# PEER routing in four groups: query projection, key scores and top-k pipelined across TensorE, ScalarE and VectorE

A Trainium2 kernel in raw Bass, reviewed for correctness before it was run.

## The reference

~~~python
import math
import jax
import jax.numpy as jnp
from jax import lax
import numpy as np
D_MODEL = 1024
BATCH = 1
SEQ = 256
DEPTH = 2
CHUNK = 64
Q_BLOCK = 128
NORM_EPS = 1e-6
DA_HEADS = 4
DA_HEAD_DIM = 64
DA_V_DIM = 2 * DA_HEAD_DIM
DA_WIDTH = DA_HEADS * DA_V_DIM
ROT_DIM = DA_HEAD_DIM // 4
ROPE_THETA = 500000.0
SSM_GROUP = 16
SSM_GROUPS = 16
SSM_WIDTH = SSM_GROUP * SSM_GROUPS
SSM_STATE = 64
RW_HEADS = 4
RW_HEAD_DIM = 64
RW_WIDTH = RW_HEADS * RW_HEAD_DIM
RW_DECAY_RANK = 32
RW_AAA_RANK = 32
RW_GATE_RANK = 64
RW_LN_EPS = 64e-5
MIX_WIDTH = DA_WIDTH + SSM_WIDTH + RW_WIDTH
DA_COLS = 3 * DA_WIDTH
RW_COLS = 3 * RW_WIDTH + RW_DECAY_RANK + RW_AAA_RANK + RW_GATE_RANK
IN_COLS = DA_COLS + SSM_WIDTH + RW_COLS
PEER_HEADS = 8
N_KEYS = 128
N_EXPERTS = N_KEYS * N_KEYS
PEER_KEY_DIM = 128
PEER_TOPK = 16
PEER_TOKEN_BLOCK = 128
kernel_name = 'hybrid_diffattn_s5_rwkv7_peer'
def rms_norm(x, g, eps=NORM_EPS):
    xf = x.astype(jnp.float32)
    y = xf * lax.rsqrt(jnp.mean(xf * xf, axis=-1, keepdims=True) + eps)
    return (y * g.astype(jnp.float32)).astype(x.dtype)
def partial_rope(t, cos, sin):
    half = ROT_DIM // 2
    c = cos[:, :, None, None, :].astype(t.dtype)
    s = sin[:, :, None, None, :].astype(t.dtype)
    r1, r2, rest = t[..., :half], t[..., half:ROT_DIM], t[..., ROT_DIM:]
    return jnp.concatenate([r1 * c - r2 * s, r2 * c + r1 * s, rest], axis=-1)
def diff_attention(cols, cos, sin, q_norm, k_norm, lam, subln, layer):
    bsz, seq, _ = cols.shape
    dt = cols.dtype
    q = cols[..., :DA_WIDTH].reshape(bsz, seq, DA_HEADS, 2, DA_HEAD_DIM)
    k = cols[..., DA_WIDTH:2 * DA_WIDTH].reshape(bsz, seq, DA_HEADS, 2, DA_HEAD_DIM)
    v = cols[..., 2 * DA_WIDTH:].reshape(bsz, seq, DA_HEADS, DA_V_DIM)
    q = partial_rope(rms_norm(q, q_norm), cos, sin)
    k = partial_rope(rms_norm(k, k_norm), cos, sin)
    lam_init = 0.8 - 0.6 * math.exp(-0.3 * layer)
    lf = lam.astype(jnp.float32)
    lam_full = jnp.exp(jnp.sum(lf[0] * lf[1])) - jnp.exp(jnp.sum(lf[2] * lf[3])) + lam_init
    scale = DA_HEAD_DIM ** -0.5
    outs = []
    for blk in range(seq // Q_BLOCK):
        q0 = blk * Q_BLOCK
        kv_end = q0 + Q_BLOCK
        s = jnp.einsum('bqhmd,bkhmd->bhmqk', q[:, q0:kv_end], k[:, :kv_end]).astype(jnp.float32) * scale
        q_chunk = (q0 + jnp.arange(Q_BLOCK)) // CHUNK
        k_chunk = jnp.arange(kv_end) // CHUNK
        s = jnp.where(k_chunk[None, :] <= q_chunk[:, None], s, -jnp.inf)
        p = jax.nn.softmax(s, axis=-1)
        a = p[:, :, 0] - lam_full * p[:, :, 1]
        outs.append(jnp.einsum('bhqk,bkhe->bqhe', a.astype(dt), v[:, :kv_end]))
    o = jnp.concatenate(outs, axis=1)
    o = rms_norm(o, subln) * (1.0 - lam_init)
    return o.reshape(bsz, seq, DA_WIDTH)
def _complex_affine_combine(e1, e2):
    a1r, a1i, b1r, b1i = e1
    a2r, a2i, b2r, b2i = e2
    ar = a2r * a1r - a2i * a1i
    ai = a2r * a1i + a2i * a1r
    br = a2r * b1r - a2i * b1i + b2r
    bi = a2r * b1i + a2i * b1r + b2i
    return (ar, ai, br, bi)
def s5_mixer(u, lam_re, lam_im, b_re, b_im, c_re, c_im, d_skip, log_dt, w_glu, b_glu, out_norm):
    bsz, seq, _ = u.shape
    f32 = jnp.float32
    uf = u.astype(f32).reshape(bsz, seq, SSM_GROUPS, SSM_GROUP)
    lr = jnp.minimum(lam_re.astype(f32), -1e-4)
    li = lam_im.astype(f32)
    step = jnp.exp(log_dt.astype(f32))[:, None]
    mag = jnp.exp(lr * step)
    abar_re = mag * jnp.cos(li * step)
    abar_im = mag * jnp.sin(li * step)
    den = lr * lr + li * li
    coef_re = ((abar_re - 1.0) * lr + abar_im * li) / den
    coef_im = (abar_im * lr - (abar_re - 1.0) * li) / den
    br, bi = b_re.astype(f32), b_im.astype(f32)
    bbar_re = coef_re[..., None] * br - coef_im[..., None] * bi
    bbar_im = coef_re[..., None] * bi + coef_im[..., None] * br
    bu_re = jnp.einsum('blgh,gph->lbgp', uf, bbar_re)
    bu_im = jnp.einsum('blgh,gph->lbgp', uf, bbar_im)
    a_re = jnp.broadcast_to(abar_re[None, None], (seq, 1, SSM_GROUPS, SSM_STATE))
    a_im = jnp.broadcast_to(abar_im[None, None], (seq, 1, SSM_GROUPS, SSM_STATE))
    _, _, xr, xi = lax.associative_scan(_complex_affine_combine, (a_re, a_im, bu_re, bu_im), axis=0)
    y = (jnp.einsum('lbgp,ghp->blgh', xr, c_re.astype(f32))
         - jnp.einsum('lbgp,ghp->blgh', xi, c_im.astype(f32))
         + d_skip.astype(f32) * uf)
    yg = jax.nn.gelu(y.reshape(bsz, seq, SSM_WIDTH), approximate=False)
    out = yg * jax.nn.sigmoid(yg @ w_glu.astype(f32) + b_glu.astype(f32))
    return rms_norm(out, out_norm).astype(u.dtype)
def rwkv7_mixer(cols, mu, decay_up, decay_w0, aaa_up, aaa_a0, gate_up, k_k, k_a, r_k, ln_w, ln_b):
    bsz, seq, _ = cols.shape
    f32 = jnp.float32
    c = cols.astype(f32)
    prev = jnp.pad(c, ((0, 0), (1, 0), (0, 0)))[:, :-1]
    c = c + (prev - c) * mu.astype(f32)
    o1, o2, o3 = RW_WIDTH, 2 * RW_WIDTH, 3 * RW_WIDTH
    o4, o5 = o3 + RW_DECAY_RANK, o3 + RW_DECAY_RANK + RW_AAA_RANK
    r, k, v = c[..., :o1], c[..., o1:o2], c[..., o2:o3]
    wd, ad, gd = c[..., o3:o4], c[..., o4:o5], c[..., o5:]
    w_log = -jax.nn.softplus(-(decay_w0.astype(f32) + jnp.tanh(wd) @ decay_up.astype(f32))) - 0.5
    decay = jnp.exp(-jnp.exp(w_log))
    a = jax.nn.sigmoid(aaa_a0.astype(f32) + ad @ aaa_up.astype(f32))
    g = jax.nn.sigmoid(gd) @ gate_up.astype(f32)
    heads = lambda t: t.reshape(bsz, seq, RW_HEADS, RW_HEAD_DIM)
    kk = heads(k * k_k.astype(f32))
    kk = kk / jnp.maximum(jnp.sqrt(jnp.sum(kk * kk, axis=-1, keepdims=True)), 1e-12)
    k = k * (1.0 + (a - 1.0) * k_a.astype(f32))
    r, k, v, decay, a = heads(r), heads(k), heads(v), heads(decay), heads(a)
    bvec = kk * a
    def step(S, inp):
        r_t, w_t, k_t, v_t, kk_t, b_t = inp
        sa = jnp.einsum('bhij,bhj->bhi', S, -kk_t)
        S = S * w_t[:, :, None, :] + sa[..., None] * b_t[:, :, None, :] + v_t[..., None] * k_t[:, :, None, :]
        return S, jnp.einsum('bhij,bhj->bhi', S, r_t)
    xs = tuple(jnp.moveaxis(t, 1, 0) for t in (r, decay, k, v, kk, bvec))
    S0 = jnp.zeros((bsz, RW_HEADS, RW_HEAD_DIM, RW_HEAD_DIM), f32)
    _, y = lax.scan(step, S0, xs)
    y = jnp.moveaxis(y, 0, 1)
    mean = jnp.mean(y, axis=-1, keepdims=True)
    var = jnp.mean(jnp.square(y - mean), axis=-1, keepdims=True)
    y = ((y - mean) * lax.rsqrt(var + RW_LN_EPS)).reshape(bsz, seq, RW_WIDTH)
    y = y * ln_w.astype(f32) + ln_b.astype(f32)
    bonus = jnp.sum(r * k * r_k.astype(f32), axis=-1, keepdims=True) * v
    y = y + bonus.reshape(bsz, seq, RW_WIDTH)
    return (y * g).astype(cols.dtype)
def peer_ffn(h, w_q, sub_keys, u_tab, v_tab):
    bsz, seq, dm = h.shape
    blocks = h.reshape(bsz * seq // PEER_TOKEN_BLOCK, PEER_TOKEN_BLOCK, dm)
    def block_fn(hb):
        q = (hb @ w_q).reshape(PEER_TOKEN_BLOCK, PEER_HEADS, 2, PEER_KEY_DIM)
        s = jnp.einsum('thmd,hmkd->thmk', q, sub_keys).astype(jnp.float32)
        top_s, top_i = lax.top_k(s, PEER_TOPK)
        cand_s = top_s[:, :, 0, :, None] + top_s[:, :, 1, None, :]
        cand_i = top_i[:, :, 0, :, None] * N_KEYS + top_i[:, :, 1, None, :]
        cand_s = cand_s.reshape(PEER_TOKEN_BLOCK, PEER_HEADS, PEER_TOPK * PEER_TOPK)
        cand_i = cand_i.reshape(PEER_TOKEN_BLOCK, PEER_HEADS, PEER_TOPK * PEER_TOPK)
        best_s, best_pos = lax.top_k(cand_s, PEER_TOPK)
        expert = jnp.take_along_axis(cand_i, best_pos, axis=-1)
        gate = jax.nn.softmax(best_s, axis=-1)
        u_sel = jnp.take(u_tab, expert, axis=0)
        act = jax.nn.gelu(jnp.einsum('thkd,td->thk', u_sel, hb).astype(jnp.float32), approximate=False)
        v_sel = jnp.take(v_tab, expert, axis=0)
        return jnp.einsum('thk,thkd->td', (gate * act).astype(hb.dtype), v_sel)
    return lax.map(block_fn, blocks).reshape(bsz, seq, dm)
def setup_inputs(seed: int = 0) -> dict:
    key = jax.random.key(seed)
    keys = list(jax.random.split(key, 48))
    f32 = jnp.float32
    def nxt():
        return keys.pop()
    def nrm(shape, scale):
        return jax.random.normal(nxt(), shape, f32) * scale
    def gain(shape):
        return 1.0 + nrm(shape, 0.02)
    x = nrm((BATCH, SEQ, D_MODEL), 1.0)
    offs = jax.random.randint(nxt(), (BATCH, 1), 0, 64, dtype=jnp.int32) * CHUNK
    positions = (offs + jnp.arange(SEQ, dtype=jnp.int32)[None, :]).astype(jnp.int32)
    n_idx = jnp.arange(SSM_STATE, dtype=f32)
    decay_base = jnp.tile(jnp.linspace(-6.0, -1.0, RW_HEAD_DIM, dtype=f32), RW_HEADS)
    return {
        'x': x,
        'positions': positions,
        'norm_mix': gain((DEPTH, D_MODEL)),
        'w_in': nrm((DEPTH, D_MODEL, IN_COLS), D_MODEL ** -0.5),
        'da_q_norm': gain((DEPTH, DA_HEADS, 2, DA_HEAD_DIM)),
        'da_k_norm': gain((DEPTH, DA_HEADS, 2, DA_HEAD_DIM)),
        'da_lambda': nrm((DEPTH, 4, DA_HEAD_DIM), 0.1),
        'da_subln': gain((DEPTH, DA_V_DIM)),
        'ssm_lambda_re': -0.5 + nrm((DEPTH, SSM_GROUPS, SSM_STATE), 0.01),
        'ssm_lambda_im': math.pi * n_idx + nrm((DEPTH, SSM_GROUPS, SSM_STATE), 0.01),
        'ssm_b_re': nrm((DEPTH, SSM_GROUPS, SSM_STATE, SSM_GROUP), (2 * SSM_GROUP) ** -0.5),
        'ssm_b_im': nrm((DEPTH, SSM_GROUPS, SSM_STATE, SSM_GROUP), (2 * SSM_GROUP) ** -0.5),
        'ssm_c_re': nrm((DEPTH, SSM_GROUPS, SSM_GROUP, SSM_STATE), (2 * SSM_STATE) ** -0.5),
        'ssm_c_im': nrm((DEPTH, SSM_GROUPS, SSM_GROUP, SSM_STATE), (2 * SSM_STATE) ** -0.5),
        'ssm_d': nrm((DEPTH, SSM_GROUPS, SSM_GROUP), 1.0),
        'ssm_log_dt': jax.random.uniform(nxt(), (DEPTH, SSM_GROUPS), f32, math.log(1e-3), math.log(1e-1)),
        'ssm_w_glu': nrm((DEPTH, SSM_WIDTH, SSM_WIDTH), SSM_WIDTH ** -0.5),
        'ssm_b_glu': nrm((DEPTH, SSM_WIDTH), 0.02),
        'ssm_out_norm': gain((DEPTH, SSM_WIDTH)),
        'rw_mu': jax.random.uniform(nxt(), (DEPTH, RW_COLS), f32, 0.0, 1.0),
        'rw_decay_up': nrm((DEPTH, RW_DECAY_RANK, RW_WIDTH), 0.1),
        'rw_decay_w0': decay_base + nrm((DEPTH, RW_WIDTH), 0.1),
        'rw_aaa_up': nrm((DEPTH, RW_AAA_RANK, RW_WIDTH), 0.1),
        'rw_aaa_a0': nrm((DEPTH, RW_WIDTH), 0.1),
        'rw_gate_up': nrm((DEPTH, RW_GATE_RANK, RW_WIDTH), RW_GATE_RANK ** -0.5),
        'rw_k_k': 0.85 + nrm((DEPTH, RW_WIDTH), 0.02),
        'rw_k_a': gain((DEPTH, RW_WIDTH)),
        'rw_r_k': nrm((DEPTH, RW_HEADS, RW_HEAD_DIM), 0.1),
        'rw_ln_w': gain((DEPTH, RW_WIDTH)),
        'rw_ln_b': nrm((DEPTH, RW_WIDTH), 0.02),
        'w_out': nrm((DEPTH, MIX_WIDTH, D_MODEL), MIX_WIDTH ** -0.5),
        'norm_ffn': gain((DEPTH, D_MODEL)),
        'peer_w_q': nrm((DEPTH, D_MODEL, PEER_HEADS * 2 * PEER_KEY_DIM), D_MODEL ** -0.5),
        'peer_sub_keys': nrm((DEPTH, PEER_HEADS, 2, N_KEYS, PEER_KEY_DIM), PEER_KEY_DIM ** -0.5),
        'peer_u': nrm((DEPTH, N_EXPERTS, D_MODEL), D_MODEL ** -0.5),
        'peer_v': nrm((DEPTH, N_EXPERTS, D_MODEL), PEER_TOPK ** -0.5),
    }
def reference(x, positions, norm_mix, w_in, da_q_norm, da_k_norm, da_lambda, da_subln,
              ssm_lambda_re, ssm_lambda_im, ssm_b_re, ssm_b_im, ssm_c_re, ssm_c_im, ssm_d,
              ssm_log_dt, ssm_w_glu, ssm_b_glu, ssm_out_norm, rw_mu, rw_decay_up, rw_decay_w0,
              rw_aaa_up, rw_aaa_a0, rw_gate_up, rw_k_k, rw_k_a, rw_r_k, rw_ln_w, rw_ln_b,
              w_out, norm_ffn, peer_w_q, peer_sub_keys, peer_u, peer_v):
    inv_freq = ROPE_THETA ** (-jnp.arange(0, ROT_DIM, 2, dtype=jnp.float32) / ROT_DIM)
    ang = positions.astype(jnp.float32)[..., None] * inv_freq
    cos, sin = jnp.cos(ang), jnp.sin(ang)
    for l in range(DEPTH):
        h = rms_norm(x, norm_mix[l])
        cols = h @ w_in[l]
        cols_a = cols[..., :DA_COLS]
        cols_b = cols[..., DA_COLS:DA_COLS + SSM_WIDTH]
        cols_c = cols[..., DA_COLS + SSM_WIDTH:]
        y_a = diff_attention(cols_a, cos, sin, da_q_norm[l], da_k_norm[l], da_lambda[l], da_subln[l], l)
        y_b = s5_mixer(cols_b, ssm_lambda_re[l], ssm_lambda_im[l], ssm_b_re[l], ssm_b_im[l],
                       ssm_c_re[l], ssm_c_im[l], ssm_d[l], ssm_log_dt[l], ssm_w_glu[l],
                       ssm_b_glu[l], ssm_out_norm[l])
        y_c = rwkv7_mixer(cols_c, rw_mu[l], rw_decay_up[l], rw_decay_w0[l], rw_aaa_up[l],
                          rw_aaa_a0[l], rw_gate_up[l], rw_k_k[l], rw_k_a[l], rw_r_k[l],
                          rw_ln_w[l], rw_ln_b[l])
        mixed = jnp.concatenate([y_a.astype(x.dtype), y_b.astype(x.dtype), y_c.astype(x.dtype)], axis=-1)
        x = x + mixed @ w_out[l]
        x = x + peer_ffn(rms_norm(x, norm_ffn[l]), peer_w_q[l], peer_sub_keys[l], peer_u[l], peer_v[l])
    return x
_drawn_inputs = setup_inputs
def setup_inputs(seed=0):
    import zlib
    import numpy as np
    out = dict(_drawn_inputs(seed))
    spreads = {}
    factors = {'da_q_norm': 3.265,
     'da_k_norm': 3.141,
     'ssm_lambda_re': 8.0,
     'ssm_b_glu': 4.935,
     'ssm_out_norm': 3.234,
     'rw_decay_up': 3.299,
     'rw_aaa_a0': 3.017,
     'rw_k_k': 4.624,
     'rw_k_a': 4.047,
     'rw_ln_w': 4.679,
     'rw_ln_b': 4.597,
     'norm_ffn': 2.767}
    for name, (base, spread) in spreads.items():
        noise = np.random.default_rng([zlib.crc32(name.encode()), seed]).standard_normal(out[name].shape)
        drawn = base * np.exp(spread * noise) if base else spread * noise
        out[name] = jnp.asarray(drawn.astype(out[name].dtype))
    for name, factor in factors.items():
        out[name] = (out[name] * factor).astype(out[name].dtype)
    return out
~~~

## The kernel before

This version passed the check below.

Parts that the change does not touch are left out, as marked.

~~~python
import math
from contextlib import ExitStack
import numpy as np
import concourse.bass as bass
from concourse import mybir
F32 = mybir.dt.float32
I32 = mybir.dt.int32
U32 = mybir.dt.uint32
ALU = mybir.AluOpType
ACT = mybir.ActivationFunctionType
AX = mybir.AxisListType
P = 128
D_MODEL = 1024
SEQ = 256
DEPTH = 2
TILES = SEQ // P
UNITS = DEPTH * TILES
KD = D_MODEL // P
CHUNK = 64
NORM_EPS = 1e-6
RW_EPS = 64e-5
HEADS = 4
HD = 64
DA_COLS = 1536
BLOCKS = 9
GROUPS, STATE, GCH = 16, 64, 16
SB = GROUPS * STATE // P
PEER_HEADS, NKEYS, TOPK = 8, 128, 16
HM = PEER_HEADS * 2
N_EXPERTS = NKEYS * NKEYS
SLOTS = PEER_HEADS * TOPK
RING = 8
ROUNDS = SLOTS // RING
USES = 2 * ROUNDS
CW = 256
WRING = 3
BC_CHUNKS = [(DA_COLS + CW * c, min(CW, BLOCKS * P - CW * c)) for c in range(5)]
DA_CHUNKS = [(CW * c, CW) for c in range(6)]
OUT_CHUNKS = [(CW * c, CW) for c in range(4)]
Q_CHUNKS = [(CW * c, CW) for c in range(8)]
CHUNKS = len(BC_CHUNKS) + len(DA_CHUNKS) + len(OUT_CHUNKS) + 1 + len(Q_CHUNKS)
BC_DONE, DA_DONE = (2, 4, 5), (7, 9, 11)
OUT_DONE, KEYS_DONE, Q_DONE = (13, 15), 16, (18, 20, 22, 24)
ON_PE = [0, 2, 4, 6]
ON_DVE = [j for j in range(RING) if j not in ON_PE]
REST_LOADS = 18
DMA_SCRATCH = 24576
STEPS = 48
ROWS_BY = [6, 12, 21, 29, 36, 42, 48, 54, 62, 70, 77, 84, 90, 97, 104, 109, 115, 122, 128, 132, 136, 140, 145,
# ... lines 50 to 52 left out
LEVELS = 7
NL = LEVELS - 1
C_DECAY = math.exp(-0.5)
SCALE = HD ** -0.5
ROT = 8
INV_FREQ = (np.float32(500000.0) ** (-np.arange(0, 16, 2, dtype=np.float32) / np.float32(16))).astype(np.float32)
TWO_PI_A = 6.28125
TWO_PI_B = float(np.float32(2 * math.pi - 6.28125))
TWO_PI_C = float(2 * math.pi - 6.28125 - TWO_PI_B)
ROUNDER = 12582912.0
PI_IN = 3.1415925
LAM_INIT = [0.8 - 0.6 * math.exp(-0.3 * layer) for layer in range(DEPTH)]
VECTORS = [("ssm_lambda_re", 8), ("ssm_lambda_im", 8), ("norm_mix", 8), ("rw_mu", 7), ("rw_decay_w0", 2),
           ("rw_aaa_a0", 2), ("ssm_b_glu", 2), ("rw_k_k", 2), ("rw_k_a", 2), ("rw_r_k", 2), ("rw_ln_w", 2),
           ("rw_ln_b", 2), ("ssm_d", 2), ("ssm_out_norm", 2), ("da_subln", 1)]
ROW = {}
# ... lines 69 to 72 left out
NROWS = _r
# ... lines 74 to 82 left out
def build_program(nc, A, out):
    ctx = ExitStack()
    with ctx:
        def sb(name, shape, dt=F32):
            return ctx.enter_context(nc.sbuf_tensor(name, shape, dt))
        def sem(name):
            return ctx.enter_context(nc.semaphore(name))
# ... lines 90 to 201 left out
        bank = [ctx.enter_context(nc.psum_tensor(f"bank{i}", [P, 512], F32)) for i in range(8)]
# ... lines 203 to 257 left out
        def _(sp):
# ... lines 259 to 269 left out
            for n, layer, t in units:
# ... lines 271 to 273 left out
                if t == 0:
# ... lines 275 to 277 left out
                    for i, name in enumerate(("da_q_norm", "da_k_norm")):
                        src = A[name][layer].rearrange("h m d -> (h m d)").unsqueeze(0)
                        sp.dma_start(gain_qk[:, i, :], src.broadcast_to([P, 512])).then_inc(s_gain, 16)
                    sp.dma_start(gain_ffn[:, :], A["norm_ffn"][layer:layer + 1, :].broadcast_to([P, D_MODEL])).then_inc(s_gain, 16)
                keys_v = A["peer_sub_keys"][layer].rearrange("h m k d -> k (h m) d")
                for src, chunks in ((w_in_v, BC_CHUNKS + DA_CHUNKS), (w_out_v, OUT_CHUNKS), (keys_v, [None]), (w_q_v, Q_CHUNKS)):
# ... lines 284 to 333 left out
        def _(act):
            own = Chain(s_act, act)
            A_ = nc.scalar.activation
# ... lines 337 to 341 left out
            for q in range(2):
                with nc.allow_non_contiguous_dma(reason="16 numbers a row"):
                    load(small[64 * q:64 * q + 64, 0:16], dt_v[q:q + 1, :].broadcast_to([64, 16]))
            with nc.allow_non_contiguous_dma(reason="two numbers a row"):
                load(ti_pos[:, :], A["positions"].rearrange("a (t p) -> p (a t)", p=P))
            for i, name in enumerate(("ssm_b_re", "ssm_b_im")):
                load(b_raw[:, i], A[name].rearrange("l (b q) p h -> (q p) (l b) h", q=2))
            for i, name in enumerate(("ssm_c_re", "ssm_c_im")):
                src = A[name].rearrange("l g h p -> (l g h) p").rearrange("(a r) p -> r a p", r=P)
                for dup in range(2):
                    load(c_raw[:, i, :, 64 * dup:64 * dup + 64], src)
            load(lam_raw[:, :], A["da_lambda"].rearrange("l a b -> (l a b)").unsqueeze(0).broadcast_to([P, 512]))
            for layer in range(DEPTH):
                load(glu_w[:, layer], A["ssm_w_glu"][layer].rearrange("(k p) n -> p k n", p=P))
# ... lines 356 to 360 left out
            def setup_rest():
# ... lines 362 to 370 left out
                act.wait_ge(s_act, own.count)
                A_(small[:, 0:1], eps[:, 0:1], ACT.Copy).then_inc(st_trig, 1)
                act.wait_ge(st_trig, 1)
            def mixing(n, layer, t):
# ... lines 375 to 380 left out
                for k in range(4):
                    ins = A_(h_cm[:, k, :], quad(0)[:, k, :], ACT.Copy, scale=col("norm_mix", layer, k))
                    if k < 3:
                        own.add(ins)
# ... lines 385 to 390 left out
                for j, (b0, nb) in enumerate(((0, 4), (4, 4), (8, 1))):
                    yield 1
                    act.wait_ge(chunk_done, CHUNKS * n + BC_DONE[j])
                    A_(raw[:, b0:b0 + nb, 1:P + 1], quad(2 + j)[:, 0:nb, :], ACT.Copy).then_inc(raw_ok, 1)
                    act.wait_ge(raw_ok, 3 * n + j + 1)
                    if j == 0:
                        for b in range(4):
                            rs = slice(32 * b, 32 * b + 32)
                            ins = A_(u4[rs, b, :, :], raw[rs, 0:2, 1:P + 1], ACT.Copy)
                            if b < 3:
                                own.add(ins)
# ... lines 402 to 409 left out
                act.wait_ge(chunk_done, CHUNKS * n + DA_DONE[2])
                A_(v_tok[:, t, :], bank[5][:, :], ACT.Copy).then_inc(v_ok, 1)
                act.wait_ge(v_ok, n + 1)
                yield 3
# ... lines 414 to 417 left out
                own(A_(rw["lora"][0:32, 0, :], cc[0:32, 6, :], ACT.Tanh))
                own(A_(rw["lora"][32:64, 0, :], cc[32:64, 6, :], ACT.Copy))
                A_(rw["lora"][64:128, 0, :], cc[64:128, 6, :], ACT.Tanh, scale=0.5).then_inc(lora_a, 1)
                act.wait_ge(lora_a, n + 1)
# ... lines 422 to 428 left out
                act.wait_ge(s_act, own.count)
                A_(rw["g"][:, :, :], quad(4)[:, 0:2, :], ACT.Copy).then_inc(lora_ok, 1)
                act.wait_ge(lora_ok, n + 1)
                act.wait_ge(qkT_ps, 2 * n + 1)
                A_(qT[:, :, :], quad(0), ACT.Copy).then_inc(qT_ok, 1)
                act.wait_ge(qT_ok, n + 1)
                yield 6
# ... lines 436 to 445 left out
                act.wait_ge(kk_sd, n + 1)
                A_(small_m[:, 8:9], eps[:, 0:1], ACT.Copy).then_inc(exps, 1)
                yield 9
                act.wait_ge(tr_ps, n + 1)
                own.add(A_(tok[:, 0:2, :, :].rearrange("p a b t -> p (a b) t"), quad(4), ACT.Copy))
                act.wait_ge(s_act, own.count)
                A_(tok[:, 2, :, :], quad(5)[:, 0:2, :], ACT.Copy).then_inc(tok_ok, 1)
                act.wait_ge(tok_ok, n + 1)
                for k in range(1, LEVELS):
                    yield 8 + k
                    act.wait_ge(pr_ps, NL * n + k)
                    A_(prod[:, :, :], quad(0), ACT.Copy).then_inc(pr_ok, 1)
                    yield 8 + k
                    act.wait_ge(pr_ok, NL * n + k)
                yield 16
                act.wait_ge(sa_ps, n + 1)
                A_(sa[:, :, :], bank[2][:, 0:256].rearrange("p (a t) -> p a t", t=HD), ACT.Copy).then_inc(sa_ok, 1)
                act.wait_ge(sa_ok, n + 1)
                yield 18
# ... lines 465 to 494 left out
                for c in range(t + 1):
                    ins = A_(aT[:, c, :, :], quad(4 + c), ACT.Copy)
                    if c < t:
                        own.add(ins)
                act.wait_ge(s_act, own.count)
                ins.then_inc(aT_ok, 1)
                act.wait_ge(aT_ok, n + 1)
                act.wait_ge(o_ps, n + 1)
                A_(o_sq[:, :], bank[2][:, :], ACT.Square).then_inc(o_sq_ok, 1)
                act.wait_ge(o_sq_ok, n + 1)
                act.wait_ge(oss_ps, n + 1)
                A_(o_rs[:, :], bank[3][:, :], ACT.Sqrt, bias=eps[:, 0:1], scale=1.0 / P).then_inc(oss_sd, 1)
                act.wait_ge(oss_sd, n + 1)
            def peer(n, layer, t):
                yield 29
                act.wait_ge(x_mid, n + 1)
                own(A_(h[:, :], x[:, t, :], ACT.Square, accum_out=small_p[:, 0:1]))
                A_(small_p[:, 1:2], small_p[:, 0:1], ACT.Sqrt, bias=eps[:, 0:1], scale=1.0 / D_MODEL).then_inc(f_sd, 1)
                act.wait_ge(f_sd, n + 1)
                yield 30
                act.wait_ge(fT_ps, 2 * n + 1)
                A_(hb_cm[:, 0:4, :], quad(2), ACT.Copy).then_inc(fT_a, 1)
                act.wait_ge(fT_a, n + 1)
                for i in range(4):
                    if i < 3:
                        act.wait_ge(key_ps, 3 * n + i + 1)
                    else:
                        act.wait_ge(chunk_done, CHUNKS * n + KEYS_DONE)
                    A_(keys_cm[:, 4 * i:4 * i + 4, :], quad(4 + i % 2), ACT.Copy).then_inc(key_ok, 1)
                    act.wait_ge(key_ok, 4 * n + i + 1)
                for i in range(4):
                    yield 31
                    act.wait_ge(chunk_done, CHUNKS * n + Q_DONE[i])
                    A_(q_cm[:, 4 * i:4 * i + 4, :], quad(i % 2), ACT.Copy).then_inc(pq_ok, 1)
                    act.wait_ge(pq_ok, 4 * n + i + 1)
                for i in range(4):
                    act.wait_ge(ps_ps, 4 * n + i + 1)
                    A_(scores[:, 4 * i:4 * i + 4, :], quad(2 + i), ACT.Copy).then_inc(ps_ok, 1)
                    act.wait_ge(ps_ok, 4 * n + i + 1)
                yield 43
                act.wait_ge(bmax_ok, n + 1)
                A_(gate[:, :], gate[:, :], ACT.Exp).then_inc(gexp_ok, 1)
                act.wait_ge(gexp_ok, n + 1)
            def gather(n, q0, q1):
                for q in range(q0, q1):
                    if q == SLOTS:
                        act.wait_ge(dots_ok, n + 1)
                        A_(dots[:, :], dots[:, :], ACT.Gelu).then_inc(act_ok, 1)
                        act.wait_ge(w_ok, n + 1)
                    if q >= SLOTS and q % RING in ON_PE:
                        act.wait_ge(s_used[q % RING], USES * n + q // RING + 1)
                        A_(diag[:, ON_PE.index(q % RING), :], ident[:, :], ACT.Copy, scale=weight[:, q - SLOTS:q - SLOTS + 1])\
                            .then_inc(s_diag, 1)
            def unit_steps(n):
                if n < UNITS:
                    yield from mixing(*units[n])
                    yield from peer(*units[n])
            for _ in unit_steps(0):
                pass
            for n, layer, t in units:
                at = 0
                for step in unit_steps(n + 1):
                    if ROWS_BY[step] > at:
                        gather(n, at, ROWS_BY[step])
                        at = ROWS_BY[step]
                gather(n, at, 2 * SLOTS)
        @block.vector
        def _(dve):
            V = nc.vector
# ... lines 564 to 570 left out
            own.add(tt(lower0[:], ti[:], pi[:], ALU.is_lt))
            own.add(V.tensor_copy(ramp[:], ti[:, 0:TOPK]))
            for k in range(LEVELS):
                own(ts(mask_i[:, k, :], xi[:], k, None, ALU.logical_shift_right))
                own(ts(level[:, k, :], mask_i[:, k, :], 1.0, None, ALU.is_equal))
            own(ts(head_ones[:], mask_i[:, 6, :], 0.0, None, ALU.is_equal))
            own(tt(lower0[:], lower0[:], level[:, 0, :], ALU.mult))
            own(tt(level[:, :, :], level[:, :, :], strict[:, :].unsqueeze(1).broadcast_to([P, LEVELS, P]), ALU.mult))
            V.tensor_copy(small_p[:, 0:1], ident[:, 0:1]).then_inc(st_masks, 1)
            dve.wait_ge(st_masks, 1)
# ... lines 581 to 590 left out
            def setup_rest():
# ... lines 592 to 606 left out
                own(stt(a0, a1, -TWO_PI_C, a0, ALU.mult, ALU.add))
                own(ts(a0, a0, PI_IN, -PI_IN, ALU.min, ALU.max))
                own(stt(a1, a0, -1.0, a0, ALU.mult, ALU.min))
                ts(a1, a1, math.pi / 2, None, ALU.add).then_inc(st_ang, 1)
# ... lines 611 to 630 left out
                own(tt(ci, ci, den, ALU.mult))
                crb, cib = (a.unsqueeze(2).broadcast_to([P, 16, GCH]) for a in (cr, ci))
                own.add(tt(b_t[:, 0], crb, b_raw[:, 0], ALU.mult))
                own.add(tt(b_t[:, 1], cib, b_raw[:, 1], ALU.mult))
# ... lines 635 to 666 left out
            def mixing(n, layer, t):
# ... lines 668 to 705 left out
                for i in range(2):
                    r8 = small_m[:, 32 + 8 * i:40 + 8 * i].unsqueeze(2).broadcast_to([P, 8, HD])
                    own.add(tt(qk[:, i, :].rearrange("p (b d) -> p b d", d=HD), bank[i][:, :].rearrange("p (b d) -> p b d", d=HD), r8, ALU.mult))
                dve.wait_ge(s_dve, own.count)
# ... lines 710 to 712 left out
                r1, r2 = r[:, :, 0:ROT], r[:, :, ROT:2 * ROT]
                c8, s8 = (a[:, 16 + ROT * t:16 + ROT * t + ROT].unsqueeze(1).broadcast_to([P, 16, ROT]) for a in (cs, sn))
                own.add(tt(qk_tmp[:, 0], r1, c8, ALU.mult))
                own.add(tt(qk_tmp[:, 1], r2, s8, ALU.mult))
# ... lines 717 to 776 left out
                for par in range(2):
                    hs = slice(2 * par, 2 * par + 2)
                    def masked_by(dst, src, mask):
                        own.add(tt(dst[:, hs, :], src, mask.unsqueeze(1).broadcast_to([P, 2, P]), ALU.mult))
                    masked_by(mT, quad(0 + par)[:, 0:2, :], strict[:, :])
                    masked_by(inv, quad(0 + par)[:, 2:4, :], lower0[:, :])
# ... lines 783 to 785 left out
                dve.wait_ge(s_dve, own.count)
                ib = ident[:, :].unsqueeze(1).broadcast_to([P, HEADS, P])
                own.add(tt(inv[:, :, :], inv[:, :, :], ib, ALU.add))
                own(tt(invT[:, :, :], mT[:, :, :], level[:, 0:1, :].broadcast_to([P, HEADS, P]), ALU.mult))
                tt(invT[:, :, :], invT[:, :, :], ib, ALU.add).then_inc(masked, 1)
                dve.wait_ge(masked, n + 1)
                def joined(k):
                    return tt(ms[k % 2][:, :, :], mT[:, :, :], level[:, k:k + 1, :].broadcast_to([P, HEADS, P]), ALU.mult)
                def phase_doubling(k):
                    if k == 0:
                        own.add(V.tensor_copy(e_cos[:, :, 0], cs[:, SB * layer:SB * layer + SB]))
                        own(V.tensor_copy(e_sin[:, :, 0], sn[:, SB * layer:SB * layer + SB]))
                    m = 1 << k
                    cm, sm = (e[:, :, m - 1:m].broadcast_to([P, SB, m]) for e in (e_cos, e_sin))
                    own.add(tt(dbl[:, :, 0:m], e_cos[:, :, 0:m], cm, ALU.mult))
                    own.add(tt(e_cos[:, :, m:2 * m], e_sin[:, :, 0:m], sm, ALU.mult))
# ... lines 802 to 878 left out
                for b in range(SB):
                    m = mag[:, SB * layer + b:SB * layer + b + 1].broadcast_to([P, P])
                    for ri in range(2):
                        first = carry[:, ri, b:b + 1] if t else 0.0
                        own.add(V.tensor_tensor_scan(z[ri][:, b, :], m, zin[ri][:, b, :], first, ALU.mult, ALU.add))
                dve.wait_ge(s_dve, own.count)
                ec, es = (e[:, :, :] for e in (e_cos, e_sin))
# ... lines 886 to 930 left out
                for i in range(nb):
                    own.add(V.tensor_reduce(small_a[:, per * i:per * i + per], bank[i][:, :].rearrange("p (a k) -> p a k", k=kv), AX.X, ALU.max))
                dve.wait_ge(s_dve, own.count)
                ts(small_a[:, 8:16], small_a[:, 0:8], -SCALE, None, ALU.mult).then_inc(max_ok, 1)
# ... lines 935 to 943 left out
                    ins = stt(probs[:, 0, hd, 0:kv], probs[:, 1, hd, 0:kv], small_a[:, 20 + hd:21 + hd], probs[:, 0, hd, 0:kv], ALU.mult, ALU.add)
                    if hd < HEADS - 1:
                        own.add(ins)
                dve.wait_ge(s_dve, own.count)
                ins.then_inc(comb_ok, 1)
                dve.wait_ge(comb_ok, n + 1)
                yield 28
                dve.wait_ge(oss_sd, n + 1)
                own(V.reciprocal(o_rs[:, :], o_rs[:, :]))
                stt(mixed[:, 0:4, :].rearrange("p a t -> p (a t)"), bank[2][:, :], subln[:, layer:layer + 1], o_rs[:, :], ALU.mult, ALU.mult).then_inc(mix_d, 1)
                dve.wait_ge(mix_d, n + 1)
                yield 29
                for i in range(2):
                    dve.wait_ge(chunk_done, CHUNKS * n + OUT_DONE[i])
                    ins = tt(x[:, t, 512 * i:512 * i + 512], x[:, t, 512 * i:512 * i + 512], bank[i][:, :], ALU.add)
                    if i == 0:
                        own.add(ins)
                dve.wait_ge(s_dve, own.count)
                ins.then_inc(x_mid, 1)
                dve.wait_ge(x_mid, n + 1)
            def peer(n, layer, t):
                yield 30
                dve.wait_ge(f_sd, n + 1)
                own(V.reciprocal(small_p[:, 2:3], small_p[:, 1:2]))
                stt(hb[:, :], x[:, t, :], small_p[:, 2:3], gain_ffn[:, :], ALU.mult, ALU.mult).then_inc(f_h, 1)
                dve.wait_ge(f_h, n + 1)
                yield 31
                dve.wait_ge(fT_ps, 2 * n + 2)
                V.tensor_copy(hb_cm[:, 4:8, :], quad(3)).then_inc(fT_v, 1)
                dve.wait_ge(fT_v, n + 1)
                yield 32
                dve.wait_ge(ps_ok, 4 * n + 4)
                for b in range(HM):
                    own.add(V.max(tops[:, b, 0:8], scores[:, b, :]))
                dve.wait_ge(s_dve, own.count)
                yield 33
                for b in range(HM):
                    own.add(V.max_index(topi[:, b, 0:8], tops[:, b, 0:8], scores[:, b, :]))
                dve.wait_ge(s_dve, own.count)
                yield 34
                for b in range(HM):
                    own.add(V.match_replace(scores[:, b, :], tops[:, b, 0:8], scores[:, b, :], -3e38))
                dve.wait_ge(s_dve, own.count)
                yield 35
                for b in range(HM):
                    own.add(V.max(tops[:, b, 8:16], scores[:, b, :]))
                dve.wait_ge(s_dve, own.count)
                yield 36
                for b in range(HM):
                    own.add(V.max_index(topi[:, b, 8:16], tops[:, b, 8:16], scores[:, b, :]))
                dve.wait_ge(s_dve, own.count)
                yield 37
                for hd in range(PEER_HEADS):
                    a = tops[:, 2 * hd, :].unsqueeze(2).broadcast_to([P, TOPK, TOPK])
                    b = tops[:, 2 * hd + 1, :].unsqueeze(1).broadcast_to([P, TOPK, TOPK])
                    own.add(tt(cand[:, hd, :].rearrange("p (a b) -> p a b", b=TOPK), a, b, ALU.add))
                dve.wait_ge(s_dve, own.count)
                yield 38
                for hd in range(PEER_HEADS):
                    own.add(V.max(best[:, hd, 0:8], cand[:, hd, :]))
                dve.wait_ge(s_dve, own.count)
                yield 39
                for hd in range(PEER_HEADS):
                    own.add(V.max_index(bpos[:, hd, 0:8], best[:, hd, 0:8], cand[:, hd, :]))
                dve.wait_ge(s_dve, own.count)
                yield 40
                for hd in range(PEER_HEADS):
                    own.add(V.match_replace(cand[:, hd, :], best[:, hd, 0:8], cand[:, hd, :], -3e38))
                dve.wait_ge(s_dve, own.count)
                yield 41
                for hd in range(PEER_HEADS):
                    own.add(V.max(best[:, hd, 8:16], cand[:, hd, :]))
                dve.wait_ge(s_dve, own.count)
                yield 42
                for hd in range(PEER_HEADS):
                    own.add(V.max_index(bpos[:, hd, 8:16], best[:, hd, 8:16], cand[:, hd, :]))
                dve.wait_ge(s_dve, own.count)
                yield 43
                g3 = gate[:, :].rearrange("p (a b) -> p a b", b=TOPK)
                tt(g3, best[:, :, :], best[:, :, 0:1].broadcast_to([P, PEER_HEADS, TOPK]), ALU.subtract).then_inc(bmax_ok, 1)
                dve.wait_ge(bmax_ok, n + 1)
                own.add(V.tensor_copy(topf[:, :, :], topi[:, :, :]))
                own.add(ts(bhi[:, :, :], bpos[:, :, :], 4, None, ALU.logical_shift_right))
                dve.wait_ge(s_dve, own.count)
                own.add(V.tensor_copy(fhi[:, :], bhi[:, :, :].rearrange("p a b -> p (a b)")))
                own.add(ts(bpos[:, :, :], bpos[:, :, :], 15, None, ALU.bitwise_and))
                dve.wait_ge(s_dve, own.count)
                own(V.tensor_copy(flo[:, :], bpos[:, :, :].rearrange("p a b -> p (a b)")))
                for m, f in ((0, fhi), (1, flo)):
                    yield 44 + m
                    own(tt(picked[:, :, :], f[:, :].unsqueeze(2).broadcast_to([P, SLOTS, TOPK]),
                           ramp[:, :].unsqueeze(1).broadcast_to([P, SLOTS, TOPK]), ALU.is_equal))
                    ids = topf[:, :, :].rearrange("p (a m) c -> p a m c", m=2)[:, :, m:m + 1, :].broadcast_to([P, PEER_HEADS, TOPK, TOPK])
                    p4 = picked[:, :, :].rearrange("p (a b) c -> p a b c", b=TOPK)
                    own(tt(p4, p4, ids, ALU.mult))
                    own(V.tensor_reduce(f[:, :], picked[:, :, :], AX.X, ALU.add))
                yield 46
                own(ts(fhi[:, :], fhi[:, :], float(NKEYS), float(layer * N_EXPERTS), ALU.mult, ALU.add))
                tt(expert[:, n % 2, :], fhi[:, :], flo[:, :], ALU.add).then_inc(ids_ok, 1)
                dve.wait_ge(ids_ok, n + 1)
                yield 47
                dve.wait_ge(gexp_ok, n + 1)
                own(V.tensor_reduce(small_p[:, 8:16], g3, AX.X, ALU.add))
                own(V.reciprocal(small_p[:, 8:16], small_p[:, 8:16]))
                own(tt(g3, g3, small_p[:, 8:16].unsqueeze(2).broadcast_to([P, PEER_HEADS, TOPK]), ALU.mult))
            def gather(n, q0, q1):
                for q in range(q0, q1):
# ... lines 1051 to 1091 left out
        def _(pe):
# ... lines 1093 to 1105 left out
            def mixing(n, layer, t):
                yield 0
                pe.wait_ge(h_ok, n + 1)
                if n:
                    pe.wait_ge(ps_ok, 4 * n)
                for k in range(KD):
                    last = tr(quad(k // 4)[:, k % 4, :], h[:, P * k:P * k + P], ident[:, :])
# ... lines 1113 to 1140 left out
                for b in range(2):
                    bs = slice(P * b, P * b + P)
                    mm(bank[2][:, bs], lora_w[0:32, layer, bs], rw["lora"][0:32, 0, :], start=True, stop=True)
                    mm(bank[3][:, bs], lora_w[32:64, layer, bs], rw["lora"][32:64, 0, :], start=True, stop=True)
                    last = mm(bank[4][:, bs], lora_w[64:128, layer, bs], rw["lora"][64:128, 0, :], start=True, stop=True)
                last.then_inc(lora_ps, 1)
                pe.wait_ge(kk_sq, n + 1)
                pe.wait_ge(v_ok, n + 1)
                mm(bank[5][:, 0:256], head_ones[:, :], rw["k2"][:, :, :].rearrange("p b t -> p (b t)"), start=True, stop=True).then_inc(kk_ps, 1)
                pe.wait_ge(qk_ok, n + 1)
                for i in range(2):
# ... lines 1152 to 1161 left out
                for b0, at, left, right in pairs:
                    for par in range(2):
                        ps_ = slice(64 * par, 64 * par + 64)
                        for pr in range(2):
                            last = mm(quad(b0 + par)[:, at + pr, :], rw[left][ps_, pr, :], rw[right][ps_, pr, :], start=True, stop=True)
                last.then_inc(mats, 1)
                yield 9
# ... lines 1169 to 1173 left out
                for k in range(1, LEVELS):
# ... lines 1175 to 1178 left out
                    for i in range(HEADS):
                        last = mm(quad(0)[:, i, :], ms[k % 2][:, i, :], inv[:, i, :], start=True, stop=True)
                    last.then_inc(pr_ps, 1)
                    yield 8 + k
                    pe.wait_ge(pr_ok, NL * n + k)
                    for i in range(HEADS):
                        if k < LEVELS - 1:
                            mm(quad(1)[:, i, :], invT[:, i, :], prod[:, i, :], start=True, stop=True)
                        last = mm(quad(2)[:, i, :], prod[:, i, :], invT[:, i, :], start=True, stop=True)
                    last.then_inc(up_ps, 1)
                yield 15
                pe.wait_ge(up_ok, NL * n + NL)
                pe.wait_ge(tok_ok, n + 1)
                if n == 0:
# ... lines 1193 to 1196 left out
                    last.then_inc(st_cps, 1)
                heads = [(2 * par + pr, par, pr, slice(64 * par, 64 * par + 64)) for par in range(2) for pr in range(2)]
                for i, par, pr, ps_ in heads:
                    dst = bank[par][:, HD * pr:HD * pr + HD]
                    mm(dst, rw["al"][ps_, pr, :], state0[ps_, pr, :], start=True, stop=False)
                    last = mm(dst, nT[:, i, :], tok[:, 0, pr, ps_], start=False, stop=True)
                last.then_inc(rhs_ps, 1)
                yield 16
                pe.wait_ge(rhs_ok, n + 1)
                for i, par, pr, ps_ in heads:
                    last = mm(bank[2][:, HD * i:HD * i + HD], invT[:, i, :], rhs[:, i, :], start=True, stop=True)
                last.then_inc(sa_ps, 1)
                pe.wait_ge(sa_ok, n + 1)
                for i, par, pr, ps_ in heads:
                    dst = quad(3 + par)[ps_, pr, :]
                    mm(dst, state0[ps_, pr, :], rw["rp"][ps_, pr, :], start=True, stop=False)
                    mm(dst, sa[:, i, :], rbT[:, i, :], start=False, stop=False)
                    mm(dst, tok[:, 0, pr, ps_], rkT[:, i, :], start=False, stop=True)
                    dst = bank[5][ps_, HD * pr:HD * pr + HD]
                    mm(dst, tok[:, 1, pr, ps_], sa[:, i, :], start=True, stop=False)
                    last = mm(dst, tok[:, 2, pr, ps_], tok[:, 0, pr, ps_], start=False, stop=True)
                last.then_inc(y_ps, 1)
                yield 17
                pe.wait_ge(y_ok, n + 1)
                mm(bank[2][:, 0:256], head_ones[:, :], rw["rk"][:, :, :].rearrange("p b t -> p (b t)"), start=True, stop=True)
                mm(bank[0][:, 0:256], head_ones[:, :], rw["y"][:, :, :].rearrange("p b t -> p (b t)"), start=True, stop=True).then_inc(mean_ps, 1)
                yield 18
                pe.wait_ge(dev_ok, n + 1)
                mm(bank[1][:, 0:256], head_ones[:, :], rw["kk"][:, :, :].rearrange("p b t -> p (b t)"), start=True, stop=True).then_inc(var_ps, 1)
                pe.wait_ge(u4_ok, n + 1)
                yield 19
                pe.wait_ge(mix_r, n + 1)
                for hf in range(2):
                    for b in range(4):
                        for ri in range(2):
                            last = mm(quad(2 * hf + ri)[:, b, :], bT[:, 2 * layer + hf, ri, :], u4[:, b, hf, :], start=True, stop=True)
                    last.then_inc(bu_ps, 1)
                yield 22
# ... lines 1235 to 1255 left out
                for m in range(2):
                    for hd in range(HEADS):
                        ms_ = slice(64 * m, 64 * m + 64)
                        last = mm(score_view(t, m, hd), qT[ms_, hd, :], kT[ms_, hd, 0:kv], start=True, stop=True)
                last.then_inc(sc_ps, 1)
                yield 27
# ... lines 1262 to 1271 left out
                pe.wait_ge(o_sq_ok, n + 1)
                mm(bank[3][:, :], ones[:, :], o_sq[:, :], start=True, stop=True).then_inc(oss_ps, 1)
                yield 28
                pe.wait_ge(mix_d, n + 1)
                for c, (c0, width) in enumerate(OUT_CHUNKS):
                    w = chunk()
                    for k in range(KD):
                        last = mm(bank[c // 2][:, CW * (c % 2):CW * (c % 2) + CW], mixed[:, k, :], w[:, k, :], start=k == 0, stop=k == KD - 1)
                    chunk_used(last)
            def peer(n, layer, t):
                yield 30
                pe.wait_ge(f_h, n + 1)
                for k in range(KD):
                    last = tr(quad(2 + k // 4)[:, k % 4, :], hb[:, P * k:P * k + P], ident[:, :])
                    if k % 4 == 3:
                        last.then_inc(fT_ps, 1)
                keys = chunk().rearrange("p k (a d) -> p (k a) d", d=P)
                for i in range(4):
                    if i > 1:
                        pe.wait_ge(key_ok, 4 * n + i - 1)
                    for b in range(4):
                        last = tr(quad(4 + i % 2)[:, b, :], keys[:, 4 * i + b, :], ident[:, :])
                    if i < 3:
                        last.then_inc(key_ps, 1)
                    else:
                        chunk_used(last)
                pe.wait_ge(fT_a, n + 1)
                yield 31
                pe.wait_ge(fT_v, n + 1)
                pe.wait_ge(x_mid, n + 1)
                for c, (c0, width) in enumerate(Q_CHUNKS):
                    w = chunk()
                    if c % 2 == 0 and c >= 4:
                        pe.wait_ge(pq_ok, 4 * n + c // 2 - 1)
                    for j in range(2):
                        b = 2 * (c % 2) + j
                        for k in range(KD):
                            last = mm(quad((c // 2) % 2)[:, b, :], w[:, k, P * j:P * j + P], hb_cm[:, k, :], start=k == 0, stop=k == KD - 1)
                    chunk_used(last)
                pe.wait_ge(key_ok, 4 * n + 4)
                for i in range(4):
                    pe.wait_ge(pq_ok, 4 * n + i + 1)
                    for b in range(4):
                        last = mm(quad(2 + i)[:, b, :], q_cm[:, 4 * i + b, :], keys_cm[:, 4 * i + b, :], start=True, stop=True)
                    last.then_inc(ps_ps, 1)
            def gather(n, q0, q1):
                for q in range(max(q0, SLOTS), q1):
                    j, use = q % RING, USES * n + q // RING
                    if q == SLOTS:
                        if n:
                            pe.wait_ge(ffn_done, n)
                        for i in range(2):
                            mm(bank[6 + i][:, :], zeros[:, :], nothing, start=True, stop=False, skip_group_check=True)
                    if j in ON_PE:
                        pe.wait_ge(s_diag, (n * ROUNDS + q // RING - ROUNDS) * len(ON_PE) + ON_PE.index(j) + 1)
                        pe.wait_ge(s_row[j], 16 * (use + 1))
                        d = diag[:, ON_PE.index(j), :]
                        mm(bank[6][:, :], d, arena[:, j, 0:512], start=False, stop=False, skip_group_check=True)
                        mm(bank[7][:, :], d, arena[:, j, 512:1024], start=False, stop=False, skip_group_check=True)\
                            .then_inc(s_used[j], 1)
                    if q == 2 * SLOTS - 1:
                        for i in range(2):
                            last = mm(bank[6 + i][:, :], zeros[:, :], nothing, start=False, stop=True, skip_group_check=True)
                        last.then_inc(y_done, 1)
            def unit_steps(n):
                if n < UNITS:
                    yield from mixing(*units[n])
                    yield from peer(*units[n])
            for _ in unit_steps(0):
                pass
            for n, layer, t in units:
                at = 0
                for step in unit_steps(n + 1):
                    if ROWS_BY[step] > at:
                        gather(n, at, ROWS_BY[step])
                        at = ROWS_BY[step]
                gather(n, at, 2 * SLOTS)
_INS = ['x', 'positions', 'norm_mix', 'w_in', 'da_q_norm', 'da_k_norm', 'da_lambda', 'da_subln', 'ssm_lambda_re',
# ... lines 1350 to 1353 left out
def kernel(**inputs):
# ... lines 1355 to 1358 left out
    for name in _INS:
        a = np.ascontiguousarray(inputs[name])
        arrays[f"in_{name}_dram"] = a
        args[name] = nc.dram_tensor(f"in_{name}_dram", a.shape, mybir.dt.from_np(a.dtype), kind="ExternalInput").ap()
    out = nc.dram_tensor("out_0_dram", (1, SEQ, D_MODEL), F32, kind="ExternalOutput").ap()
# ... lines 1364 to 1367 left out
~~~

## The change

The query projection, the key scores and the two-level top-k of the PEER layer used to run as three whole stages, with VectorE starting only when all sixteen score blocks were in SBUF. The change cuts the work into four groups of two heads. TensorE issues the score products of a group once its queries have been copied out, for groups 0 to 2 after the next two query chunks, ScalarE evacuates them, and VectorE can run the full top-k of groups 0 and 1 while later query chunks are still being multiplied. The new step numbers spread the work over steps 31 to 43, between the expert rows of the previous unit.

~~~diff
--- before.py
+++ after.py
@@ -522,16 +522,16 @@
                         act.wait_ge(chunk_done, CHUNKS * n + KEYS_DONE)
                     A_(keys_cm[:, 4 * i:4 * i + 4, :], quad(4 + i % 2), ACT.Copy).then_inc(key_ok, 1)
                     act.wait_ge(key_ok, 4 * n + i + 1)
                 for i in range(4):
-                    yield 31
+                    yield 31 + 3 * max(i - 1, 0)
                     act.wait_ge(chunk_done, CHUNKS * n + Q_DONE[i])
                     A_(q_cm[:, 4 * i:4 * i + 4, :], quad(i % 2), ACT.Copy).then_inc(pq_ok, 1)
                     act.wait_ge(pq_ok, 4 * n + i + 1)
-                for i in range(4):
-                    act.wait_ge(ps_ps, 4 * n + i + 1)
-                    A_(scores[:, 4 * i:4 * i + 4, :], quad(2 + i), ACT.Copy).then_inc(ps_ok, 1)
-                    act.wait_ge(ps_ok, 4 * n + i + 1)
+                    for m in ((), (0,), (1,), (2, 3))[i]:
+                        act.wait_ge(ps_ps, 4 * n + m + 1)
+                        A_(scores[:, 4 * m:4 * m + 4, :], quad(2 + m), ACT.Copy).then_inc(ps_ok, 1)
+                        act.wait_ge(ps_ok, 4 * n + m + 1)
                 yield 43
                 act.wait_ge(bmax_ok, n + 1)
                 A_(gate[:, :], gate[:, :], ACT.Exp).then_inc(gexp_ok, 1)
                 act.wait_ge(gexp_ok, n + 1)
@@ -970,55 +970,49 @@
                 yield 31
                 dve.wait_ge(fT_ps, 2 * n + 2)
                 V.tensor_copy(hb_cm[:, 4:8, :], quad(3)).then_inc(fT_v, 1)
                 dve.wait_ge(fT_v, n + 1)
-                yield 32
-                dve.wait_ge(ps_ok, 4 * n + 4)
-                for b in range(HM):
-                    own.add(V.max(tops[:, b, 0:8], scores[:, b, :]))
-                dve.wait_ge(s_dve, own.count)
-                yield 33
-                for b in range(HM):
-                    own.add(V.max_index(topi[:, b, 0:8], tops[:, b, 0:8], scores[:, b, :]))
-                dve.wait_ge(s_dve, own.count)
-                yield 34
-                for b in range(HM):
-                    own.add(V.match_replace(scores[:, b, :], tops[:, b, 0:8], scores[:, b, :], -3e38))
-                dve.wait_ge(s_dve, own.count)
-                yield 35
-                for b in range(HM):
-                    own.add(V.max(tops[:, b, 8:16], scores[:, b, :]))
-                dve.wait_ge(s_dve, own.count)
-                yield 36
-                for b in range(HM):
-                    own.add(V.max_index(topi[:, b, 8:16], tops[:, b, 8:16], scores[:, b, :]))
-                dve.wait_ge(s_dve, own.count)
-                yield 37
-                for hd in range(PEER_HEADS):
-                    a = tops[:, 2 * hd, :].unsqueeze(2).broadcast_to([P, TOPK, TOPK])
-                    b = tops[:, 2 * hd + 1, :].unsqueeze(1).broadcast_to([P, TOPK, TOPK])
-                    own.add(tt(cand[:, hd, :].rearrange("p (a b) -> p a b", b=TOPK), a, b, ALU.add))
-                dve.wait_ge(s_dve, own.count)
-                yield 38
-                for hd in range(PEER_HEADS):
-                    own.add(V.max(best[:, hd, 0:8], cand[:, hd, :]))
-                dve.wait_ge(s_dve, own.count)
-                yield 39
-                for hd in range(PEER_HEADS):
-                    own.add(V.max_index(bpos[:, hd, 0:8], best[:, hd, 0:8], cand[:, hd, :]))
-                dve.wait_ge(s_dve, own.count)
-                yield 40
-                for hd in range(PEER_HEADS):
-                    own.add(V.match_replace(cand[:, hd, :], best[:, hd, 0:8], cand[:, hd, :], -3e38))
-                dve.wait_ge(s_dve, own.count)
-                yield 41
-                for hd in range(PEER_HEADS):
-                    own.add(V.max(best[:, hd, 8:16], cand[:, hd, :]))
-                dve.wait_ge(s_dve, own.count)
-                yield 42
-                for hd in range(PEER_HEADS):
-                    own.add(V.max_index(bpos[:, hd, 8:16], best[:, hd, 8:16], cand[:, hd, :]))
-                dve.wait_ge(s_dve, own.count)
+                for i in range(4):
+                    blocks, heads = range(4 * i, 4 * i + 4), range(2 * i, 2 * i + 2)
+                    yield 32 + 3 * i
+                    dve.wait_ge(ps_ok, 4 * n + i + 1)
+                    for b in blocks:
+                        own.add(V.max(tops[:, b, 0:8], scores[:, b, :]))
+                    dve.wait_ge(s_dve, own.count)
+                    for b in blocks:
+                        own.add(V.max_index(topi[:, b, 0:8], tops[:, b, 0:8], scores[:, b, :]))
+                    dve.wait_ge(s_dve, own.count)
+                    for b in blocks:
+                        own.add(V.match_replace(scores[:, b, :], tops[:, b, 0:8], scores[:, b, :], -3e38))
+                    dve.wait_ge(s_dve, own.count)
+                    yield 33 + 3 * i
+                    for b in blocks:
+                        own.add(V.max(tops[:, b, 8:16], scores[:, b, :]))
+                    dve.wait_ge(s_dve, own.count)
+                    for b in blocks:
+                        own.add(V.max_index(topi[:, b, 8:16], tops[:, b, 8:16], scores[:, b, :]))
+                    dve.wait_ge(s_dve, own.count)
+                    for hd in heads:
+                        first = tops[:, 2 * hd, :].unsqueeze(2).broadcast_to([P, TOPK, TOPK])
+                        second = tops[:, 2 * hd + 1, :].unsqueeze(1).broadcast_to([P, TOPK, TOPK])
+                        own.add(tt(cand[:, hd, :].rearrange("p (a b) -> p a b", b=TOPK), first, second, ALU.add))
+                    dve.wait_ge(s_dve, own.count)
+                    yield 34 + 3 * i
+                    for hd in heads:
+                        own.add(V.max(best[:, hd, 0:8], cand[:, hd, :]))
+                    dve.wait_ge(s_dve, own.count)
+                    for hd in heads:
+                        own.add(V.max_index(bpos[:, hd, 0:8], best[:, hd, 0:8], cand[:, hd, :]))
+                    dve.wait_ge(s_dve, own.count)
+                    for hd in heads:
+                        own.add(V.match_replace(cand[:, hd, :], best[:, hd, 0:8], cand[:, hd, :], -3e38))
+                    dve.wait_ge(s_dve, own.count)
+                    for hd in heads:
+                        own.add(V.max(best[:, hd, 8:16], cand[:, hd, :]))
+                    dve.wait_ge(s_dve, own.count)
+                    for hd in heads:
+                        own.add(V.max_index(bpos[:, hd, 8:16], best[:, hd, 8:16], cand[:, hd, :]))
+                    dve.wait_ge(s_dve, own.count)
                 yield 43
                 g3 = gate[:, :].rearrange("p (a b) -> p a b", b=TOPK)
                 tt(g3, best[:, :, :], best[:, :, 0:1].broadcast_to([P, PEER_HEADS, TOPK]), ALU.subtract).then_inc(bmax_ok, 1)
                 dve.wait_ge(bmax_ok, n + 1)
@@ -1299,22 +1293,25 @@
                 yield 31
                 pe.wait_ge(fT_v, n + 1)
                 pe.wait_ge(x_mid, n + 1)
                 for c, (c0, width) in enumerate(Q_CHUNKS):
+                    if c in (4, 6):
+                        yield 31 + 3 * (c // 2 - 1)
                     w = chunk()
                     if c % 2 == 0 and c >= 4:
                         pe.wait_ge(pq_ok, 4 * n + c // 2 - 1)
                     for j in range(2):
                         b = 2 * (c % 2) + j
                         for k in range(KD):
                             last = mm(quad((c // 2) % 2)[:, b, :], w[:, k, P * j:P * j + P], hb_cm[:, k, :], start=k == 0, stop=k == KD - 1)
                     chunk_used(last)
-                pe.wait_ge(key_ok, 4 * n + 4)
-                for i in range(4):
-                    pe.wait_ge(pq_ok, 4 * n + i + 1)
-                    for b in range(4):
-                        last = mm(quad(2 + i)[:, b, :], q_cm[:, 4 * i + b, :], keys_cm[:, 4 * i + b, :], start=True, stop=True)
-                    last.then_inc(ps_ps, 1)
+                    for i in {3: (0,), 5: (1,), 7: (2, 3)}.get(c, ()):
+                        if i == 0:
+                            pe.wait_ge(key_ok, 4 * n + 4)
+                        pe.wait_ge(pq_ok, 4 * n + i + 1)
+                        for b in range(4):
+                            last = mm(quad(2 + i)[:, b, :], q_cm[:, 4 * i + b, :], keys_cm[:, 4 * i + b, :], start=True, stop=True)
+                        last.then_inc(ps_ps, 1)
             def gather(n, q0, q1):
                 for q in range(max(q0, SLOTS), q1):
                     j, use = q % RING, USES * n + q // RING
                     if q == SLOTS:
~~~

## The check

The check is the build for the chip, then a run in the instruction-level simulator with its race detector on. The run must end, and the outputs must be finite and agree with the reference within bounds. The ways it can end:

A. it passes
B. a data race: two accesses to the same memory (SBUF, PSUM or DRAM) that nothing orders, a PSUM bank conflict among them
C. a semaphore race: a wait that different increments can meet, or an increment or clear that is not ordered with a wait and can change what the wait sees
D. deadlock or hang: instructions wait on each other for ever, whether the build finds the cycle, the simulator stops, or the run times out
E. NaN or inf turns up in an output or on the way
F. wrong values: finite, but they differ from the reference by more than the check allows
G. a read of memory that was never written or still holds another tile's data, or an access out of bounds
H. the build refuses the kernel: no space, an operand or instruction that the hardware rules do not allow, or a check of the builder such as low-precision accumulation
I. the chip stops the program with an error

## The review, before the run

**Step order across engines (deadlock).** Every engine runs `gather(n, at, ROWS_BY[step])` before the work of a step. A producer must therefore not sit at a higher step than its consumer.
- TensorE runs chunks 0–3 and score group 0 at step 31, chunks 4–5 and group 1 at 34, and chunks 6–7 with groups 2 and 3 at 37.
- ScalarE yields `31 + 3 * max(i - 1, 0)`, which gives 31, 31, 34, 37 and then 43.
- VectorE waits for group i at `32 + 3 * i`, which gives 32, 35, 38, 41.

ScalarE makes `ps_ok` 1, 2, 3 and 4 at steps 31, 34, 37 and 37, so each precedes its reader. VectorE's last group yields 41, 42, 43 and the next yield is again 43. All sequences are monotone and inside `STEPS = 48`.

**Waits inside one step.**
- Step 31: ScalarE copies query 0 after `chunk_done` 18 and query 1 after 20. TensorE's group 0 needs `key_ok` 4n+4 and `pq_ok` 4n+1, neither of which depends on it. ScalarE then waits for `ps_ps` 4n+1.
- Step 34: chunk 4 needs `pq_ok` 4n+1 and group 1 needs 4n+2, both from step 31. ScalarE waits for `chunk_done` 22, then `ps_ps` 4n+2.
- Step 37: chunk 6 needs `pq_ok` 4n+2 and group 2 needs 4n+3. Group 3 needs 4n+4, which ScalarE gives after `chunk_done` 24 and before it waits for any later score.

No cycle was found.

**Counts.** Each unit still makes 4 `pq_ok`, 4 `ps_ps`, 4 `ps_ok` and 24 `chunk_done`. The tuple `((), (0,), (1,), (2, 3))` and the dictionary `{3: (0,), 5: (1,), 7: (2, 3)}` each cover groups 0 to 3 once, in order. Each semaphore has one incrementing engine. The next unit's `pe.wait_ge(ps_ok, 4 * n)` still means that all four copies ended.

**PSUM.**
- Queries alternate between banks 0 and 1. Chunk 4 reuses bank 0 after `pq_ok` 4n+1, and chunk 6 reuses bank 1 after 4n+2.
- Scores use banks 2 to 5. Banks 2 and 3 are released by `fT_a` and `fT_v`, which TensorE waits for before the queries. Banks 4 and 5 are released by `key_ok` 4n+4.
- ScalarE reads bank 2 while TensorE moves to banks 0 and 3. Gather matmuls use banks 6 and 7. The Trainium skill's PSUM page treats simultaneous access to one bank and quadrant as an error; no such pair appears here.
- The new yields fall between two-chunk bank groups, so no accumulation group is split.

**VectorE hazards.** Every dependent pass is still followed by `dve.wait_ge(s_dve, own.count)`, including `max_index` before the in-place `match_replace` on `scores` and on `cand`. ScalarE writes `scores[:, 4 * m:4 * m + 4, :]` while VectorE works on an earlier, disjoint block range. Rewriting `scores` in the next unit still follows `bmax_ok`.

**Values and indices.** Group i uses blocks 4i to 4i+3, which are both key halves of heads 2i and 2i+1. All of `tops`, `topi`, `best` and `bpos` is filled before VectorE's second `yield 43`. The arithmetic is unchanged, and no new uninitialised read or shape appears.

**Weight ring.** `chunk()` and `chunk_used(last)` keep their order. The added yields only delay consumption.

**Least trusted place.** The SBUF allocations are not shown, and the visible buffers probably share space within the 224 KiB that the Trainium skill's SBUF page gives a partition. `scores` and `cand` are now written while `hb_cm` still feeds chunks 4–7 and later blocks of `q_cm` and `keys_cm` are live.
- If `cand` started at the same address as `q_cm`, `keys_cm` or `scores`, it would be safe. Heads 2i and 2i+1 cover 512 floats, exactly blocks 4i to 4i+3, which are consumed by then.
- The same holds for `scores` laid over `q_cm` or `keys_cm`.
- Sharing with `hb_cm`, or at a shifted offset, could race. Nothing shown indicates such a layout, but no visible line excludes it.

Chances: A 86%, B 6%, C 1%, D 3%, E 0.5%, F 2%, G 0.5%, H 0.5%, I 0.5%.

Forecast: A

## The result

The version passed the check.

## Which parts matter

Each of these was run through the same check:

- the change without its part at lines 530 to 533 (from `for i in range(4):`) of the kernel before: deadlocked ("DeadlockException: Deadlock detected! / simulate(): machine quiescent with 27 timeline(s) still parked — deadlock: /   core 0 I-173: parked on SemWait { wait: SyncWait { sync_type: semaphore, id: 125, ant_name: Some("chunk_multiplied"), wait_mode: sem_ge_imm, wait_value: Some(47), wait_reg: None }, receive_overhead_ns: 0 }")
- the change without its part at lines 974 to 1020 (from `yield 32`) of the kernel before: deadlocked ("DeadlockException: Deadlock detected! / simulate(): machine quiescent with 27 timeline(s) still parked — deadlock: /   core 0 I-173: parked on SemWait { wait: SyncWait { sync_type: semaphore, id: 125, ant_name: Some("chunk_multiplied"), wait_mode: sem_ge_imm, wait_value: Some(47), wait_reg: None }, receive_overhead_ns: 0 }")
- the change without its part at lines 1311 to 1316 (from `pe.wait_ge(key_ok, 4 * n + 4)`) of the kernel before: deadlocked ("DeadlockException: Deadlock detected! / simulate(): machine quiescent with 18 timeline(s) still parked — deadlock: /   core 0 I-164: parked on SemWait { wait: SyncWait { sync_type: semaphore, id: 125, ant_name: Some("chunk_multiplied"), wait_mode: sem_ge_imm, wait_value: Some(45), wait_reg: None }, receive_overhead_ns: 0 }")

## Why

**What the runs decide: step order between engines.** In every later unit, `gather(n, at, ROWS_BY[step])` runs before each step's work. Nobody can therefore reach a step without finishing the earlier rows.

The change places each score group so that no consumer sits below its producer:
- TensorE makes groups 0, 1, 2 and 3 at steps 31, 34, 37 and 37.
- ScalarE copies them out at 31, 34, 37 and 37.
- VectorE reads them at 32, 35, 38 and 41 (`yield 32 + 3 * i`, `dve.wait_ge(ps_ok, 4 * n + i + 1)`).

The three parts only work together; each run that left one out deadlocked. `CHUNKS` is 5+6+4+1+8 = 24, so waits of 45 and 47 lie in the second unit, n = 1. Unit 0 has no gather between its steps. No printed wait has either value. The parked instruction is most likely the weight loader, in lines left out, and so a symptom. If it waits two behind with `WRING = 3`, then 44 or 46 chunks were done.

*Without the TensorE part:* in code order TensorE finishes chunks 0–3 at step 31 (24 + 20 = 44), then gathers at `yield 34`. All scores come after chunk 7, at step 37. ScalarE, still at step 31, sits at `act.wait_ge(ps_ps, 4 * n + m + 1)`, before its own gather for step 34. So ScalarE waits for TensorE's step 37. TensorE, in its earlier gather, waits on `s_diag` for the diagonals of any `ON_PE` rows there, which ScalarE makes only after that wait; the `ROWS_BY` values that set those rows are left out.

*Without the ScalarE part:* every score copy comes after the query copy at step 37. VectorE waits for `ps_ok` at step 32, before its later rows.

*Without the VectorE part:* VectorE waits at step 32 for `4 * n + 4`, while ScalarE gives the fourth count at step 37.

In these last two, 46 done chunks means that TensorE ended chunk 5 at step 34 and stopped before chunk 6 ended. The likely cycle has two halves. VectorE waits for ScalarE's step 37. ScalarE and TensorE stand in the gather before it, lacking rows because VectorE no longer frees its slots in the ring of 8. The row loader and the later `ROWS_BY` values are left out, so that half is inferred.

**Inside one step.** Chunk 6 needs `pq_ok` 4n+2, given at step 31. Group 3 needs 4n+4, given before ScalarE waits for any score of step 37. Had ScalarE waited for group 3 ahead of its fourth query copy, the two would block each other (not run).

**PSUM.** Queries reuse banks 0 and 1 only after `pe.wait_ge(pq_ok, 4 * n + c // 2 - 1)`. Scores take banks 2 to 5, already released by `fT_a`, `fT_v` and `key_ok` 4n+4. Group 0 waits for that last count before its products. Without the wait for `fT_v` a TensorE write could meet VectorE's read of bank 3 (not run).

**VectorE data.** Group i uses blocks 4i to 4i+3, exactly both halves of heads 2i and 2i+1. Each dependent pass ends in `dve.wait_ge(s_dve, own.count)`. A head range that ran ahead of its blocks would have read `tops` not yet filled in that unit (not run).

**Not settled.** The parked lists are cut after one entry, so the full cycles were not shown. The new yields were not left out on their own. The SBUF layout is not printed; the pass shows only that the run raised no race over it.

## On a chip

The pass leaves open whether the overlap is clean, and any faster, at real engine timing. ScalarE now reads score banks while TensorE writes the query banks, and the Trainium skill's page on PSUM says that two engines in one bank and quadrant at the same time raise an error and can corrupt data; by the code's bank numbers and waits they stay apart. No timing on a chip is shown.

## The review in hindsight

The review was right. The step that decided it was "A producer must therefore not sit at a higher step than its consumer", followed by the table of steps for all three engines. Each run with one part left out breaks exactly that rule, and each deadlocked.

One real gap: the rule was stated without tracing what makes the gather a link between engines. The chain is printed in part. TensorE waits on `s_diag`, ScalarE waits on `s_used`, and TensorE's gather also waits on `s_row`. Following it would have shown that only units after the first can deadlock this way, since unit 0 runs with no gather between its steps.

The place named as least trusted, shared SBUF space, raised nothing in the run. The review had said that no printed line excluded it.

## What to carry to other kernels

When several engines' programs are interleaved with a second stream by numbered steps, list for each semaphore the step of its producer and of its consumer. A consumer at a lower step than its producer can deadlock through the second stream, even when the stages themselves form no cycle. Check a trip in which the second stream is active: the parked wait values put the deadlock of all three partial versions here in the second unit. A change that regroups a stage shared by several engines needs that list made again for all of them.
